# A change to a kernel

A Trainium2 kernel in Tile for eight cores. Each change is traced through the code before it is run; then its result is given, and at the end why.

## The inputs

From the reference program:

~~~python
D_MODEL = 1024
BATCH = 1
SEQ = 256
DEPTH = 1
DEC_BATCH = 1
DEC_SEQ = 512
PAST_LEN = 128
RET_HEADS = 8
RET_DK = 64
RET_DV = 64
RET_WIDTH = RET_HEADS * RET_DV
RET_CHUNK = 128
ROPE_BASE = 10000.0
HG_HEADS = 4
HG_DK = 128
HG_DV = 128
HG_KDIM = HG_HEADS * HG_DK
HG_WIDTH = HG_HEADS * HG_DV
HG_CHUNK = 64
HG_SUB = 8
D_FF = 2816
CONV_W = 3
EPS = 1e-6
IN_SPLITS = (RET_HEADS * RET_DK, RET_HEADS * RET_DK, RET_WIDTH, RET_WIDTH,
             HG_KDIM, HG_KDIM, HG_KDIM, HG_WIDTH, HG_WIDTH, D_MODEL, D_MODEL)
D_IN = 2 * RET_HEADS * RET_DK + 2 * RET_WIDTH + 3 * HG_KDIM + 2 * HG_WIDTH + 2 * D_MODEL
F32 = jnp.float32
kernel_name = "hybrid_retention_hgrn2_convffn_encoder"
_drawn_inputs = setup_float32
def setup_float32(seed: int = 0) -> dict:
    key = jax.random.key(0)
    ks = jax.random.split(key, 16)
    def dense(k, shape, fan_in):
        return jax.random.normal(k, shape, F32) * fan_in ** -0.5
    def gain(k, shape):
        return 1.0 + 0.02 * jax.random.normal(k, shape, F32)
    return {
        "x_prompt": jax.random.normal(ks[0], (BATCH, SEQ, D_MODEL), F32),
        "x_sample": jax.random.normal(ks[1], (DEC_BATCH, DEC_SEQ, D_MODEL), F32),
        "w_in": dense(ks[2], (DEPTH, D_MODEL, D_IN), D_MODEL),
        "lower_bounds": 0.1 * jax.random.normal(ks[3], (DEPTH + 1, 2, HG_KDIM), F32),
        "w_ret_norm": gain(ks[4], (DEPTH, RET_WIDTH)),
        "w_hg_norm": gain(ks[5], (DEPTH, HG_WIDTH)),
        "w_ret_up": dense(ks[6], (DEPTH, RET_WIDTH, D_MODEL), RET_WIDTH),
        "w_hg_up": dense(ks[7], (DEPTH, HG_WIDTH, D_MODEL), HG_WIDTH),
        "w_out": dense(ks[8], (DEPTH, D_MODEL, D_MODEL), D_MODEL),
        "norm_mix": gain(ks[9], (DEPTH, D_MODEL)),
        "norm_ffn": gain(ks[10], (DEPTH, D_MODEL)),
        "w_ffn_in": dense(ks[11], (DEPTH, D_MODEL, 2 * D_FF), D_MODEL),
        "conv_w": dense(ks[12], (DEPTH, CONV_W, D_FF), CONV_W),
        "conv_b": 0.01 * jax.random.normal(ks[13], (DEPTH, D_FF), F32),
        "w_ffn_down": dense(ks[14], (DEPTH, D_FF, D_MODEL), D_FF),
        "norm_final": gain(ks[15], (D_MODEL,)),
    }
def setup_float32(seed=0):
    import zlib
    import numpy as np
    out = dict(_drawn_inputs(seed))
    spreads = {}
    factors = {'lower_bounds': 8.0,
     'w_ret_norm': 28.754,
     'w_hg_norm': 27.09,
     'norm_mix': 3.305,
     'norm_ffn': 14.338,
     'conv_b': 39.736,
     'norm_final': 8.191}
    for name, (base, spread) in spreads.items():
        noise = np.random.default_rng([zlib.crc32(name.encode()), seed]).standard_normal(out[name].shape)
        drawn = base * np.exp(spread * noise) if base else spread * noise
        out[name] = jnp.asarray(drawn.astype(out[name].dtype))
    for name, factor in factors.items():
        out[name] = (out[name] * factor).astype(out[name].dtype)
    return out
def setup_inputs():
    return {k: jnp.asarray(v).astype(jnp.bfloat16) for k, v in setup_float32(0).items()}
~~~

## The kernel

This version passes the check below. Parts that the changes do not touch are left out, as marked.

~~~python
import ml_dtypes
import numpy as np
import concourse.bass as bass
from concourse import mybir
BF = mybir.dt.bfloat16
F32 = mybir.dt.float32
I32 = mybir.dt.int32
ALU = mybir.AluOpType
ACT = mybir.ActivationFunctionType
ALL = [list(range(8))]
EPS = 1e-6
EIGHT = ("core_a", "core_b", "hbm")
SMALL = (1, 2, 4, 8, 16, 32)
# ... lines 14 to 23 left out
def _tables():
    bf = ml_dtypes.bfloat16
    half = 32
    inv = 10000.0 ** (-np.arange(half, dtype=np.float64) / half)
    ang = inv[:, None] * np.arange(512, dtype=np.float64)[None, :]
    pos_cos = np.tile(np.cos(ang), (4, 1))
    pos_sin = np.tile(np.sin(ang), (4, 1))
    trig = np.stack(
# ... lines 32 to 37 left out
    perm = np.zeros((128, 128))
    for blk in (0, 64):
        for m in range(32):
            perm[blk + m + 32, blk + m] = -1.0
            perm[blk + m, blk + m + 32] = 1.0
    ident = np.eye(128)
    place = np.zeros((128, 2, 128))
    for p in range(64):
        for hf in range(2):
            place[p, hf, hf * 64 + p] = 1.0
            place[64 + p, hf, hf * 64 + p] = 1.0
    sel = np.zeros((128, 8, 12))
    bsel = np.zeros((12, 8, 128))
    for k in range(4):
        for hf in range(2):
            sel[64 * hf : 64 * hf + 64, k, 2 * k + hf] = 1.0 / 64
            bsel[2 * k + hf, k, 64 * hf : 64 * hf + 64] = 1.0
        sel[:, 4 + k, 8 + k] = 1.0 / 128
        bsel[8 + k, 4 + k, :] = 1.0
    mats = np.concatenate([perm, place[:, 0], place[:, 1], sel.reshape(128, 96)], axis=1)
    bsel = bsel.reshape(12, 1024)
# ... lines 59 to 67 left out
    masks = []
    for par in (1, 0):
        for s in SMALL:
            cols = a[(a // s) % 2 == par]
            x = a[:, None] ^ cols[None, :]
            masks.append(((x >= s) & (x < 2 * s)).astype(np.int32))
    masks = np.stack(masks, axis=1)
    masks = np.concatenate([masks, masks], axis=0)
    return trig.astype(bf), ident.astype(bf), mats.astype(bf), bsel.astype(bf), dec.astype(bf), masks
def kernel(tc, ins, outs):
# ... lines 78 to 85 left out
    V, S, G, PE, SP = nc.vector, nc.scalar, nc.gpsimd, nc.tensor, nc.sync
    w_in = ins["w_in"][0].rearrange("(k p) c -> p k c", p=128)
    w_ffn = ins["w_ffn_in"][0].rearrange("(k p) c -> p k c", p=128)
    from contextlib import ExitStack
    with ExitStack() as st:
        st.enter_context(tc.manual_schedule())
        cp = st.enter_context(tc.tile_pool(name="const", bufs=1))
# ... lines 93 to 102 stand in the diff
            return cp.tile(list(shape), dtype, name=name, tag=tag, bufs=bufs)
        warm = T([128, 1], F32, "warm")
        epsc = T([128, 1], F32, "epsc")
        xo = T([96, 1024], BF, "xo")
        SP.dma_start(out=xo[0:64, :], in_=ins["x_sample"][0])
        S.dma_start(out=xo[64:96, :], in_=ins["x_prompt"][0])
        identt = T([128, 128], BF, "identt")
        SP.dma_start(out=identt[:], in_=ident_d[:, :])
        ident = identt[:]
        V.memset(epsc[:], EPS)
        V.memset(warm[:], 1.0)
        S.activation(warm[:], warm[:], ACT.Sqrt)
        nm = T([128, 8], BF, "nm")
        SP.dma_start(out=nm[:], in_=ins["norm_mix"][0].rearrange("(k p) -> p k", p=128))
        pid = SP.partition_id()
        w_hf = T([128, 8, 128], BF, "w_hf")
        w_hq = T([128, 8, 128], BF, "w_hq")
        w_v = T([128, 8, 192], BF, "w_v")
        w_qk = T([128, 8, 128], BF, "w_qk")
        w_rg = T([128, 8, 128], BF, "w_rg")
        w_ga = T([128, 8, 128], BF, "w_ga")
        w_gb = T([128, 8, 128], BF, "w_gb")
        def col(off, n, mul):
            return w_in[:, :, bass.ds(pid * mul + off, n)]
# ... lines 127 to 133 stand in the diff
                out=lbt[d * 64 : d * 64 + 64, :],
                in_=ins["lower_bounds"][:, d, :].rearrange("l p -> p l"),
# ... lines 136 to 141 stand in the diff
            rs = T([96, 1], F32, tag + "_rs")
# ... lines 143 to 158 stand in the diff
            for q in range(2):
                V.tensor_tensor(dsts[2][:, 4 * q : 4 * q + 4, :], pts[q][:, :, 64:96], nw[:, 4 * q : 4 * q + 4].unsqueeze(2).to_broadcast([128, 4, 32]), ALU.mult)
        AG = "R p k f -> S p k (R f)"
        A2A = "R p S f -> S p R f"
        class Exchange:
# ... lines 164 to 168 left out
            def gather(self, i, src, pat):
                self.inc[i] = self.cc.remote_dma_broadcast_einops(self.outs[i][:], src[:], remote_sem=self.cc.sems[i], repeat=pat)
            def scatter(self, i, src, pat):
                self.inc[i] = self.cc.remote_dma_broadcast_einops(self.outs[i][:], src[:], remote_sem=self.cc.sems[i], rearrange=pat)
            def wait(self, i):
                self.cc.wait_inc(self.cc.sems[i], self.inc[i], acquire=[self.outs[i][:]])
            def close(self):
                self.cm.__exit__(None, None, None)
        def gather_rows(srcs, dsts):
            e = Exchange(dsts)
            for i in range(3):
                e.gather(i, srcs[i], AG)
            for i in range(3):
                e.wait(i)
            e.close()
# ... lines 184 to 195 stand in the diff
        SP.dma_start(out=w_v[:, :, 128:192], in_=col(1024, 64, 64))
        SP.dma_start(out=w_rg[:, :, 0:64], in_=col(1536, 64, 64))
        SP.dma_start(out=w_rg[:, :, 64:128], in_=col(4096, 64, 64))
        masks = T([128, 12, 32], I32, "masks")
        SP.dma_start(out=masks[:], in_=masks_d[:, :, :])
        SP.dma_start(out=w_qk[:, :, 0:64], in_=col(0, 64, 64))
        SP.dma_start(out=w_qk[:, :, 64:128], in_=col(512, 64, 64))
        gw = T([128, 1], BF, "gw")
        SP.dma_start(out=gw[0:64, :], in_=ins["w_ret_norm"][:, :].rearrange("o p -> p o"))
        SP.dma_start(out=gw[64:128, :], in_=ins["w_hg_norm"][:, :].rearrange("o p -> p o"))
        mats = T([128, 480], BF, "mats")
        SP.dma_start(out=mats[:], in_=mats_d[:, :])
        perm = mats[:, 0:128]
        place = [mats[:, 128:256], mats[:, 256:384]]
        sel = mats[:, 384:480].rearrange("p (k m) -> p k m", m=12)
        bselt = T([12, 1024], BF, "bsel")
        SP.dma_start(out=bselt[:], in_=bsel_d[:, :])
        bsel = bselt[:].rearrange("p (k m) -> p k m", m=128)
        trig = T([128, 2, 768], BF, "trig")
        SP.dma_start(out=trig[:], in_=trig_d[:, :, :])
        dec = T([128, 896], BF, "dec")
        SP.dma_start(out=dec[:], in_=dec_d[bass.ds(pid, 1), :, :].rearrange("o p m -> p (o m)"))
        SP.dma_start(out=w_ga[:], in_=col(4608, 128, 128))
        SP.dma_start(out=w_gb[:], in_=col(5632, 128, 128))
        w_up = T([128, 8, 1024], BF, "w_up", "w16a")
        w_ru, w_hu = w_up[:, 0:4, :], w_up[:, 4:8, :]
        w_o = T([128, 8, 1024], BF, "w_o", "w16b")
        nf = T([128, 8], BF, "nf")
        w_fu = T([128, 8, 352], BF, "w_fu")
        w_fv = T([128, 8, 352], BF, "w_fv")
        cw = T([128, 3, 3], BF, "cw")
        cb = T([128, 3], BF, "cb")
        nfin = T([96, 1024], BF, "nfin")
        wdv = ins["w_ffn_down"][0].rearrange("(R q) n -> q R n", R=8)
        w_d = {2: T([128, 8, 1024], BF, "w_d2", "w16c")}
        SP.dma_start(out=w_ru, in_=ins["w_ret_up"][0].rearrange("(k p) c -> p k c", p=128))
        SP.dma_start(out=w_hu, in_=ins["w_hg_up"][0].rearrange("(k p) c -> p k c", p=128))
        for q in range(2):
            SP.dma_start(out=w_o[:, 4 * q : 4 * q + 4, :], in_=ins["w_out"][0].rearrange("(k p) c -> p k c", p=128)[:, 4 * q : 4 * q + 4, :])
        SP.dma_start(out=nf[:], in_=ins["norm_ffn"][0].rearrange("(k p) -> p k", p=128))
        SP.dma_start(out=w_fu[:], in_=w_ffn[:, :, bass.ds(pid * 352, 352)])
        SP.dma_start(out=w_fv[:], in_=w_ffn[:, :, bass.ds(pid * 352 + 2816, 352)])
        for t in range(3):
            n = 128 if t < 2 else 96
            SP.dma_start(
# ... lines 241 to 243 left out
            SP.dma_start(
# ... lines 245 to 247 left out
        SP.dma_start(out=nfin[:], in_=ins["norm_final"][:].unsqueeze(0).to_broadcast([96, 1024]))
        for q in range(2):
            SP.dma_start(out=w_d[2][0:96, 4 * q : 4 * q + 4], in_=wdv[256:352, 4 * q : 4 * q + 4])
        def proj_s(p, w, c0, m, hs, q):
            for k in range(4):
# ... lines 253 to 275 stand in the diff
        low = T([128, 1], F32, "low")
        oml = T([128, 1], F32, "oml")
        noml = T([128, 1], F32, "noml")
        S.activation(low[:], lbd[:], ACT.Sigmoid)
# ... lines 280 to 292 stand in the diff
            Tf[s] = T([128, 768 // s], F32, f"tf{s}")
            tv = Tf[s // 2][:].rearrange("p (b two) -> p b two", two=2)
            V.tensor_tensor(Tf[s][:], tv[:, :, 0], tv[:, :, 1], ALU.mult)
        def spread(s):
            nb = 384 // s
# ... lines 298 to 313 stand in the diff
            base = A[p0:p1, c0 : c0 + 1]
            return bass.AP(base.tensor, base.offset, [base.ap[0], [640, 6], [1, n]])
        def ablk(t):
            return 512 * t if t < 4 else 640 * t - 128 * (t - 4)
        def halves(x, s, changed):
            b = x[:, 0, 0:1]
            nb = 768 // (2 * s)
# ... lines 321 to 332 stand in the diff
                    o = slice(hf * 64, hf * 64 + 64)
                    def part(a, slot, par):
# ... lines 335 to 348 stand in the diff
            for q in range(2):
                t = 2 * u + q
                for k in range(8):
                    lh = HS[k // 4][:, k % 4, t * 128 : (t + 1) * 128] if t < 4 else HP[:, k, (t - 4) * 128 : (t - 3) * 128]
# ... lines 353 to 367 stand in the diff
        def scores(t):
            w = 512 if t < 4 else 256
            q0 = 0 if t < 4 else 512
            jt = t if t < 4 else t - 4
            c0 = t * 512 if t < 4 else 2048 + (t - 4) * 256
            pc = sm("pc")
# ... lines 374 to 400 stand in the diff
                scores(t + 1)
                yield
# ... lines 403 to 429 stand in the diff
            PE.matmul(pl[0:64, t, :], lhsT=x[0:64, 1, c : c + 64], rhs=x[0:64, 0, c + 64 : c + 128], start=True, stop=True)
            PE.matmul(pl[64:128, t, :], lhsT=x[64:128, 0, c + 64 : c + 128], rhs=x[64:128, 1, c : c + 64], start=True, stop=True)
        S.copy(diag_ap(0, 64, 64, 64), pl[0:64])
        S.copy(diag_ap(64, 128, 0, 64), pl[64:128])
        next(fill, None)
        cur = 1 - cur
        x, xn = X[cur], X[1 - cur]
        V.tensor_scalar(xn[:, 0, 384:512], x[:, 0, 384:512], Tf[128][:, 2:3], None, ALU.mult)
# ... lines 438 to 467 stand in the diff
        RO = T([64, 8, 96], BF, "RO")
        ROr = T([64, 8, 96], BF, "ROr")
        OB = T([128, 8, 96], BF, "OB")
        OBr = T([128, 8, 96], BF, "OBr")
        GG = [T([128, 8, 96], BF, f"GG{i}") for i in range(2)]
# ... lines 473 to 505 stand in the diff
                PE.matmul(pp[:], lhsT=place[hf][a : a + 64, :], rhs=src[a : a + 64, hf::2, :], start=(hf == 0), stop=(hf == 1))
# ... lines 507 to 569 stand in the diff
        gather_rows(src2, [HS2[0], HS2[1], HP2])
        for t in range(2):
            w = T([128, 8, 1024], BF, f"w_d{t}", f"w16{'ab'[t]}")
            for q in range(2):
                G.tensor_copy(w[0:1, 4 * q, 0:1], HP2[0:1, 0, 0:1])
                SP.dma_start(out=w[:, 4 * q : 4 * q + 4], in_=wdv[t * 128 : t * 128 + 128, 4 * q : 4 * q + 4])
            w_d[t] = w
        cwf = T([128, 3, 3], F32, "cwf")
        cbf = T([128, 3], F32, "cbf")
        for t in range(3):
            n = 128 if t < 2 else 96
            G.tensor_copy(cwf[0:n, t, :], cw[0:n, t, :])
            G.tensor_copy(cbf[0:n, t : t + 1], cb[0:n, t : t + 1])
# ... lines 583 to 625 stand in the diff
                        stop=(t == 2 and r == 7),
                    )
        down((0, 1), 0)
# ... lines 629 to 647 stand in the diff
        e4.wait(0)
        e4.close()
        SP.dma_start(out=outs[1][0].rearrange("(r p) n -> p r n", p=64), in_=fin[0:64, :, :])
        S.dma_start(out=outs[0][0].rearrange("(r p) n -> p r n", p=32), in_=fin[64:96, :, :])
~~~

## The check

Each version is built for the chip and then run in the instruction-level simulator with its race detector on. The run must end, and the outputs must be finite and agree with the reference within bounds. A version can fail by a data race, a semaphore race, a deadlock, NaN or inf, wrong values, a read of memory that it has not written, or a refusal by the build. The simulator fills memory that was never written with NaN and refuses most reads of bytes that still belong to an earlier tile. Tile gives a tile its slot at its first write; tiles of one tag take their slots in the order in which the code first writes them, while other ready work may be reordered; a deadlock over slots is found when the kernel is built.

## Change 1, to the kernel above

~~~diff
--- before.py
+++ after.py
@@ -93,10 +93,9 @@
         ps = st.enter_context(
             tc.tile_pool(name="ps", bufs=1, space=bass.MemoryType.PSUM)
         )
-        def big(name="big"):
-            return ps.tile([128, 1024], F32, name=name, tag="big", bufs=2)
+        BUFS = {"pj": 4, "sm": 2, "plf": 2, "plb": 2}
         def sm(name="sm", shape=(128, 512), dtype=F32, tag="sm"):
-            return ps.tile(list(shape), dtype, name=name, tag=tag, bufs=2 if tag == "sm" else 1)
+            return ps.tile(list(shape), dtype, name=name, tag=tag, bufs=BUFS[tag])
         def T(shape, dtype=BF, name=None, tag=None, bufs=1):
             if tag is None:
                 return cp.tile(list(shape), dtype, name=name)
@@ -127,7 +126,7 @@
         SP.dma_start(out=w_hf[:, :, 0:64], in_=col(2560, 64, 64))
         SP.dma_start(out=w_hf[:, :, 64:128], in_=col(3072, 64, 64))
         SP.dma_start(out=w_hq[:, :, 0:64], in_=col(2048, 64, 64))
-        SP.dma_start(out=w_hq[:, :, 64:128], in_=col(2048, 64, 64))
+        G.tensor_copy(w_hq[:, :, 64:128], w_hq[:, :, 0:64])
         lbt = T([128, 2], BF, "lbt")
         for d in range(2):
             SP.dma_start(
@@ -136,6 +135,13 @@
             )
         g = T([128, 768], F32, "g")
         V.memset(g[:, 0:1], 1.0)
+        V.memset(g[:, 512:513], 1.0)
+        dummy = T([128, 512], BF, "dummy")
+        V.memset(dummy[:], 0.0)
+        def keep_warm(n):
+            p = sm("p_warm")
+            for _ in range(n):
+                PE.matmul(p[:], lhsT=dummy[:, 0:128], rhs=dummy[:], start=True, stop=True)
         def row_rs(ss2, tag):
             ss = T([96, 1], F32, tag + "_s1")
             V.tensor_tensor(ss[:], ss2[:, 0:1], ss2[:, 1:2], ALU.add)
@@ -143,16 +149,15 @@
             S.activation(rs[:], ss[:], ACT.Sqrt, bias=epsc[0:96, :], scale=1.0 / 1024)
             V.reciprocal(rs[:], rs[:])
             return rs
-        def norm_transpose(src, rs, nw, dsts, tag):
-            xs = T([96, 1024], BF, tag + "_xs", "xs", 1)
-            V.tensor_scalar(xs[:, 0:512], src[:, 0:512], rs[:], None, ALU.mult)
-            S.activation(xs[:, 512:1024], src[:, 512:1024], ACT.Copy, scale=rs[:])
+        def norm_transpose(halves_, rs, nw, dsts, tag):
+            xs = [T([96, 512], BF, f"{tag}_xs{q}", f"xs{q}", 1) for q in range(2)]
+            V.tensor_scalar(xs[0][:], halves_[0], rs[:], None, ALU.mult)
+            S.activation(xs[1][:], halves_[1], ACT.Copy, scale=rs[:])
             pts = []
             for q in range(2):
                 pt = sm("pt", (128, 4, 96), BF)
                 for k in range(4):
-                    kk = 4 * q + k
-                    PE.transpose(pt[:, k, :], xs[:, kk * 128 : (kk + 1) * 128], ident[0:96, 0:96])
+                    PE.transpose(pt[:, k, :], xs[q][:, k * 128 : (k + 1) * 128], ident[0:96, 0:96])
                 pts.append(pt)
             for q in range(2):
                 V.tensor_tensor(dsts[q][:], pts[q][:, :, 0:64], nw[:, 4 * q : 4 * q + 4].unsqueeze(2).to_broadcast([128, 4, 64]), ALU.mult)
@@ -184,12 +189,14 @@
         src1 = [T([128, 4, 64], BF, "hsa"), T([128, 4, 64], BF, "hsb"), T([128, 8, 32], BF, "hp")]
         HS = [T([128, 4, 512], BF, "HSa", "HSa"), T([128, 4, 512], BF, "HSb", "HSb")]
         HP = T([128, 8, 256], BF, "HP", "HP")
-        sq1 = T([96, 1024], BF, "n1_sq", "sq", 1)
+        keep_warm(8)
+        sq1 = [T([96, 512], BF, f"n1_sq{q}", f"sq{q}", 1) for q in range(2)]
         ss1 = T([96, 2], F32, "n1_ss")
-        S.activation(sq1[:, 0:512], xo[:, 0:512], ACT.Square, accum_out=ss1[:, 0:1])
-        V.scalar_tensor_tensor(sq1[:, 512:1024], xo[:, 512:1024], 1.0, xo[:, 512:1024], ALU.mult, ALU.mult, accum_out=ss1[:, 1:2])
+        S.activation(sq1[0][:], xo[:, 0:512], ACT.Square, accum_out=ss1[:, 0:1])
+        V.scalar_tensor_tensor(sq1[1][:], xo[:, 512:1024], 1.0, xo[:, 512:1024], ALU.mult, ALU.mult, accum_out=ss1[:, 1:2])
         rs1 = row_rs(ss1, "n1")
-        norm_transpose(xo, rs1, nm, src1, "n1")
+        norm_transpose([xo[:, 0:512], xo[:, 512:1024]], rs1, nm, src1, "n1")
+        keep_warm(9)
         gather_rows(src1, [HS[0], HS[1], HP])
         G.tensor_copy(w_v[0:1, 0, 0:1], HS[1][0:1, 0, 0:1])
         SP.dma_start(out=w_v[:, :, 0:128], in_=w_in[:, :, bass.ds((pid // 2) * 128 + 3584, 128)])
@@ -253,23 +260,25 @@
                 PE.matmul(p[0:m, 0:512], lhsT=w[:, 4 * q + k, c0 : c0 + m], rhs=hs[q][:, k, :], start=(q == 0 and k == 0), stop=(q == 1 and k == 3))
         def proj_p(p, w, c0, m, hp):
             for k in range(8):
-                PE.matmul(p[0:m, 512:768], lhsT=w[:, k, c0 : c0 + m], rhs=hp[:, k, :], start=(k == 0), stop=(k == 7))
-        def proj(w, c0, m, hs, hp, name):
-            p = big(name)
-            proj_s(p, w, c0, m, hs, 0)
-            proj_s(p, w, c0, m, hs, 1)
-            proj_p(p, w, c0, m, hp)
-            return p
+                PE.matmul(p[0:m, 0:256], lhsT=w[:, k, c0 : c0 + m], rhs=hp[:, k, :], start=(k == 0), stop=(k == 7))
+        def proj(w, c0, m, hs, hp, name, tag="pj"):
+            pS, pP = sm(name + "s", tag=tag), sm(name + "p", tag=tag)
+            proj_s(pS, w, c0, m, hs, 0)
+            proj_s(pS, w, c0, m, hs, 1)
+            proj_p(pP, w, c0, m, hp)
+            return pS, pP
         def proj2(ws, names, hs, hp):
-            ps_ = [big(n) for n in names]
+            pS = [sm(n + "s", tag="pj") for n in names]
+            pP = [sm(n + "p", tag="pj") for n in names]
             for q in range(2):
-                for p, (w, c0, m) in zip(ps_, ws):
+                for p, (w, c0, m) in zip(pS, ws):
                     proj_s(p, w, c0, m, hs, q)
-            for p, (w, c0, m) in zip(ps_, ws):
+            for p, (w, c0, m) in zip(pP, ws):
                 proj_p(p, w, c0, m, hp)
-            return ps_
-        def rows(ap, sample):
-            return ap[:, 0:512].rearrange("p (r f) -> p r f", f=64) if sample else ap[:, 512:768].rearrange("p (r f) -> p r f", f=32)
+            return list(zip(pS, pP))
+        SEG = ((0, 512, 64), (512, 256, 32))
+        def rows(ap, f):
+            return ap.rearrange("p (r f) -> p r f", f=f)
         S.activation(warm[:], warm[:], ACT.Sigmoid)
         lbd = T([128, 1], F32, "lbd")
         V.tensor_tensor(lbd[:], lbt[:, 0:1], lbt[:, 1:2], ALU.subtract)
@@ -280,13 +289,19 @@
         S.activation(oml[:], lbd[:], ACT.Sigmoid, scale=-1.0)
         V.tensor_scalar(noml[:], oml[:], -1.0, None, ALU.mult)
         p_f, p_q = proj2([(w_hf, 0, 128), (w_hq, 0, 128)], ["p_hf", "p_hq"], HS, HP)
-        sig = T([128, 768], F32, "sig", "f3k", 5)
-        qs = T([128, 768], F32, "qs", "f3k", 5)
-        S.activation(sig[:], p_f[:, 0:768], ACT.Sigmoid)
-        S.activation(qs[:], p_q[:, 0:768], ACT.Sigmoid)
-        V.tensor_scalar(g[0:64, :], sig[0:64, :], oml[0:64, :], low[0:64, :], ALU.mult, ALU.add)
-        V.tensor_scalar(g[64:128, 1:768], sig[64:128, 0:767], oml[64:128, :], low[64:128, :], ALU.mult, ALU.add)
-        V.memset(g[64:128, 512:513], 1.0)
+        sig = [T([128, n], F32, f"sig{i}", f"sig{i}") for i, (_, n, _) in enumerate(SEG)]
+        qs = [T([128, n], F32, f"qs{i}", f"qs{i}") for i, (_, n, _) in enumerate(SEG)]
+        Q0 = T([128, 768], BF, "Q0")
+        X = [T([128, 2, 768], BF, "XA"), T([128, 2, 768], BF, "XB")]
+        for i, (r0, n, _) in enumerate(SEG):
+            S.activation(sig[i][:], p_f[i][:, 0:n], ACT.Sigmoid)
+            S.activation(qs[i][:], p_q[i][:, 0:n], ACT.Sigmoid)
+            S.activation(Q0[64:128, r0 : r0 + n], sig[i][64:128, :], ACT.Identity, bias=oml[64:128, :], scale=noml[64:128, :])
+            G.tensor_scalar(X[0][0:64, 1, r0 : r0 + n], sig[i][0:64, :], noml[0:64, :], oml[0:64, :], ALU.mult, ALU.add)
+            V.tensor_scalar(g[0:64, r0 : r0 + n], sig[i][0:64, :], oml[0:64, :], low[0:64, :], ALU.mult, ALU.add)
+            V.tensor_scalar(g[64:128, r0 + 1 : r0 + n], sig[i][64:128, 0 : n - 1], oml[64:128, :], low[64:128, :], ALU.mult, ALU.add)
+            V.tensor_tensor(Q0[0:64, r0 : r0 + n], p_q[i][0:64, 0:n], qs[i][0:64, :], ALU.mult)
+            V.tensor_tensor(X[0][64:128, 1, r0 : r0 + n], p_q[i][64:128, 0:n], qs[i][64:128, :], ALU.mult)
         Tf = {1: g}
         Tx = {}
         def total(s):
@@ -298,16 +313,10 @@
             Tx[s] = T([128, 2, nb, s], BF, f"tx{s % 3}", f"tx{s % 3}", 2)
             tb = Tf[s][:, 0:1]
             G.tensor_copy(Tx[s][:], bass.AP(tb.tensor, tb.offset, [tb.ap[0], [1, 2], [2, nb], [0, s]]))
-        Q0 = T([128, 768], BF, "Q0")
-        X = [T([128, 2, 768], BF, "XA"), T([128, 2, 768], BF, "XB")]
         spread(1)
+        V.tensor_tensor(X[0][:, 0, :], Q0[:], g[:], ALU.mult)
         total(2)
         spread(2)
-        S.activation(Q0[64:128, :], sig[64:128, :], ACT.Identity, bias=oml[64:128, :], scale=noml[64:128, :])
-        S.activation(X[0][0:64, 1, :], sig[0:64, :], ACT.Identity, bias=oml[0:64, :], scale=noml[0:64, :])
-        V.tensor_tensor(Q0[0:64, :], p_q[0:64, 0:768], qs[0:64, :], ALU.mult)
-        V.tensor_tensor(X[0][64:128, 1, :], p_q[64:128, 0:768], qs[64:128, :], ALU.mult)
-        V.tensor_tensor(X[0][:, 0, :], Q0[:], g[:], ALU.mult)
         C64 = T([128, 6, 64], BF, "C64")
         A = T([128, 3328], BF, "A", "A")
         def diag_ap(p0, p1, c0, n):
@@ -321,12 +330,9 @@
             if changed:
                 return bass.AP(b.tensor, b.offset + s, [b.ap[0], [768 - s, 2], [2 * s, nb], [1, s]])
             return bass.AP(b.tensor, b.offset, [b.ap[0], [768 + s, 2], [2 * s, nb], [1, s]])
-        def update(x, xn, s):
-            V.tensor_tensor(halves(xn, s, True), halves(x, s, True), Tx[s][:], ALU.mult)
-            V.tensor_copy(halves(xn, s, False), halves(x, s, False))
-        def small(x, s):
-            pf = sm("plf", (128, 6, 32), F32, "plf")
-            pb = sm("plb", (128, 6, 32), F32, "plb")
+        def level_matmuls(x, s):
+            pf = sm("plf", (128, 256), F32, "plf")[:, 0:192].rearrange("p (t i) -> p t i", t=6)
+            pb = sm("plb", (128, 256), F32, "plb")[:, 0:192].rearrange("p (t i) -> p t i", t=6)
             for t in range(6):
                 for hf in range(2):
                     c = t * 128 + hf * 64
@@ -335,14 +341,14 @@
                         return x[a : a + 64, slot, c : c + 64].rearrange("p (b two i) -> p b two i", two=2, i=s)[:, :, par, :]
                     PE.matmul(pf[o, t, :].rearrange("p (b i) -> p b i", i=s), lhsT=x[0:64, 1, c : c + 64], rhs=part(0, 0, 1), start=True, stop=True)
                     PE.matmul(pb[o, t, :].rearrange("p (b i) -> p b i", i=s), lhsT=x[64:128, 0, c : c + 64], rhs=part(64, 1, 0), start=True, stop=True)
-            cv = C64[:].rearrange("p t (b two i) -> p t b two i", two=2, i=s)
-            i0 = SMALL.index(s)
-            for pp, par, mi in ((pf, 1, i0), (pb, 0, 6 + i0)):
-                V.copy_predicated(
-                    cv[:, :, :, par, :],
-                    masks[:, mi : mi + 1, :].to_broadcast([128, 6, 32]).rearrange("p t (b i) -> p t b i", i=s),
-                    pp[:].rearrange("p t (b i) -> p t b i", i=s),
-                )
+            return pf, pb
+        def keep_scores(pp, s, par):
+            mi = SMALL.index(s) + (0 if par else 6)
+            V.copy_predicated(
+                C64[:].rearrange("p t (b two i) -> p t b two i", two=2, i=s)[:, :, :, par, :],
+                masks[:, mi : mi + 1, :].to_broadcast([128, 6, 32]).rearrange("p t (b i) -> p t b i", i=s),
+                pp.rearrange("p t (b i) -> p t b i", i=s),
+            )
         vb = T([128, 6, 192], BF, "vb")
         def values(u):
             pv = sm("pv", (128, 2, 192), F32)
@@ -353,15 +359,10 @@
                     PE.matmul(pv[:, q, :], lhsT=lh, rhs=w_v[:, k, :], start=(k == 0), stop=(k == 7))
             S.copy(vb[:, 2 * u : 2 * u + 2, :], pv[:])
         GT = T([128, 8, 96], BF, "GT")
-        def head_gates():
-            p = proj(w_rg, 0, 128, HS, HP, "p_rg")
-            gsig = T([128, 768], F32, "gsig", "f3k", 5)
-            S.activation(gsig[:], p[:, 0:768], ACT.Sigmoid)
-            return p, gsig
         def gate_out(p, gsig):
-            for sample in (True, False):
-                f0, f1 = (0, 64) if sample else (64, 96)
-                V.scalar_tensor_tensor(GT[:, :, f0:f1], rows(p, sample), gw[:], rows(gsig[:], sample), ALU.mult, ALU.mult)
+            for i, (r0, n, f) in enumerate(SEG):
+                f0 = 0 if i == 0 else 64
+                V.scalar_tensor_tensor(GT[:, :, f0 : f0 + f], rows(p[i][:, 0:n], f), gw[:], rows(gsig[i][:], f), ALU.mult, ALU.mult)
         AR = T([128, 2560], BF, "AR", "AR")
         kT = T([64, 768], BF, "kT")
         qT = T([64, 768], BF, "qT")
@@ -374,27 +375,37 @@
             PE.matmul(pc[:, 0:w], lhsT=kT[:, t * 128 : (t + 1) * 128], rhs=qT[:, q0 : q0 + w], start=True, stop=True)
             V.tensor_tensor(AR[:, c0 : c0 + w], pc[:, 0:w], dec[:, 384 - 128 * jt : 384 - 128 * jt + w], ALU.mult)
         def filler():
-            gate_out(*rg)
-            values(2)
+            pS, pP = sm("p_rgs", tag="pj"), sm("p_rgp", tag="pj")
+            proj_s(pS, w_rg, 0, 128, HS, 0)
             yield
-            p = big("p_qk")
-            proj_s(p, w_qk, 0, 128, HS, 0)
-            proj_s(p, w_qk, 0, 128, HS, 1)
+            proj_s(pS, w_rg, 0, 128, HS, 1)
             yield
-            proj_p(p, w_qk, 0, 128, HP)
+            proj_p(pP, w_rg, 0, 128, HP)
+            gsig = [T([128, n], F32, f"gsig{i}", f"sig{i}") for i, (_, n, _) in enumerate(SEG)]
+            for i, (_, n, _) in enumerate(SEG):
+                S.activation(gsig[i][:], (pS, pP)[i][:, 0:n], ACT.Sigmoid)
+            yield
+            qS, qP = sm("p_qks", tag="pj"), sm("p_qkp", tag="pj")
+            proj_s(qS, w_qk, 0, 128, HS, 0)
+            gate_out((pS, pP), gsig)
+            yield
+            proj_s(qS, w_qk, 0, 128, HS, 1)
+            yield
+            proj_p(qP, w_qk, 0, 128, HP)
             qk = T([128, 768], BF, "qk")
-            S.copy(qk[:], p[:, 0:768])
-            yield
-            pr = big("p_rot")
-            PE.matmul(pr[:, 0:512], lhsT=perm, rhs=qk[:, 0:512], start=True, stop=True)
-            PE.matmul(pr[:, 512:768], lhsT=perm, rhs=qk[:, 512:768], start=True, stop=True)
+            S.copy(qk[:, 0:512], qS[:])
+            S.copy(qk[:, 512:768], qP[:, 0:256])
             r1 = T([128, 768], BF, "r1")
             r2 = T([128, 768], BF, "r2")
-            V.tensor_tensor(r1[:], p[:, 0:768], trig[:, 0, :], ALU.mult)
+            V.tensor_tensor(r2[:], qk[:], trig[:, 1, :], ALU.mult)
+            V.tensor_tensor(r1[:], qk[:], trig[:, 0, :], ALU.mult)
             yield
-            V.tensor_tensor(r2[:], pr[:, 0:768], trig[:, 1, :], ALU.mult)
-            V.tensor_tensor(kT[:], r1[64:128, :], r2[64:128, :], ALU.add)
-            V.tensor_tensor(qT[:], r1[0:64, :], r2[0:64, :], ALU.add)
+            for r0, n, _ in SEG:
+                pr = sm("p_rot")
+                PE.matmul(pr[:, 0:n], lhsT=perm, rhs=r2[:, r0 : r0 + n], start=True, stop=False)
+                PE.matmul(pr[:, 0:n], lhsT=ident, rhs=r1[:, r0 : r0 + n], start=False, stop=True)
+                S.copy(kT[:, r0 : r0 + n], pr[64:128, 0:n])
+                S.copy(qT[:, r0 : r0 + n], pr[0:64, 0:n])
             yield
             for t in (0, 2, 4):
                 scores(t)
@@ -403,27 +414,39 @@
         fill = filler()
         values(0)
         values(1)
-        rg = head_gates()
         pl = sm("pl", (128, 6, 64), F32)
         for t in range(6):
             for hf in range(2):
                 c = t * 128 + hf * 64
                 PE.matmul(pl[hf * 64 : hf * 64 + 64, t, :], lhsT=X[0][:, 1, c : c + 64], rhs=Q0[:, c : c + 64], start=True, stop=True)
         S.copy(C64[:], pl[:])
+        values(2)
         cur = 0
+        prev = None
         for s in SMALL:
-            update(X[cur], X[1 - cur], s)
-            small(X[cur], s)
-            if 2 * s < 128:
+            x, xn = X[cur], X[1 - cur]
+            pf, pb = level_matmuls(x, s)
+            V.tensor_tensor(halves(xn, s, True), halves(x, s, True), Tx[s][:], ALU.mult)
+            if prev:
+                keep_scores(prev[1], prev[0], 1)
+            V.tensor_copy(halves(xn, s, False), halves(x, s, False))
+            if prev:
+                keep_scores(prev[2], prev[0], 0)
+            prev = (s, pf, pb)
+            if 4 * s <= 128:
                 total(4 * s)
-                if 4 * s < 128:
-                    spread(4 * s)
+            if 4 * s < 128:
+                spread(4 * s)
             next(fill, None)
             cur = 1 - cur
-        S.copy(diag_ap(0, 64, 0, 64), C64[0:64])
-        S.copy(diag_ap(64, 128, 64, 64), C64[64:128])
-        x = X[cur]
-        update(x, X[1 - cur], 64)
+        for hf in range(2):
+            S.copy(diag_ap(64 * hf, 64 * hf + 64, 64 * hf, 64), C64[64 * hf : 64 * hf + 64])
+            for a, pp in ((0, pf), (32, pb)):
+                p0 = 64 * hf + a
+                S.copy(diag_ap(p0, p0 + 32, 64 * hf + 32 - a, 32), pp[p0 : p0 + 32])
+        x, xn = X[cur], X[1 - cur]
+        V.tensor_tensor(halves(xn, 64, True), halves(x, 64, True), Tx[64][:], ALU.mult)
+        S.copy(halves(xn, 64, False), halves(x, 64, False))
         pl = sm("pl", (128, 6, 64), F32)
         for t in range(6):
             c = t * 128
@@ -438,30 +461,32 @@
         V.tensor_scalar(xn[:, 1, 0:128], x[:, 1, 0:128], Tf[128][:, 1:2], None, ALU.mult)
         S.copy(xn[:, 0, 256:384], x[:, 0, 256:384])
         S.copy(xn[:, 1, 128:256], x[:, 1, 128:256])
-        pb = big("p128")
+        pbs = [sm("p128", tag="pj") for _ in range(2)]
         for t in range(6):
-            dst = pb[:, 512 * (t % 2) + 128 * (t // 2) : 512 * (t % 2) + 128 * (t // 2) + 128]
+            dst = pbs[t % 2][:, 128 * (t // 2) : 128 * (t // 2) + 128]
             if t % 2 == 0:
                 PE.matmul(dst, lhsT=x[0:64, 1, t * 128 : (t + 1) * 128], rhs=x[0:64, 0, (t + 1) * 128 : (t + 2) * 128], start=True, stop=True)
             else:
                 PE.matmul(dst, lhsT=x[64:128, 0, t * 128 : (t + 1) * 128], rhs=x[64:128, 1, (t - 1) * 128 : t * 128], start=True, stop=True)
         ab = A[:, 0:1]
-        S.copy(
-            bass.AP(ab.tensor, ab.offset + 128, [ab.ap[0], [1280, 3], [384, 2], [1, 128]]),
-            pb[:].rearrange("p (q u i) -> p u q i", u=4, q=2)[:, 0:3],
-        )
+        for q in range(2):
+            S.copy(
+                bass.AP(ab.tensor, ab.offset + 128 + 384 * q, [ab.ap[0], [1280, 3], [1, 128]]),
+                pbs[q][:, 0:384].rearrange("p (u i) -> p u i", u=3),
+            )
         next(fill, None)
-        pb = big("p256")
+        pbs = [sm("p256", tag="pj") for _ in range(2)]
         for t in range(4):
-            dst = pb[:, t * 256 : (t + 1) * 256]
+            dst = pbs[t // 2][:, (t % 2) * 256 : (t % 2 + 1) * 256]
             if t < 2:
                 PE.matmul(dst, lhsT=xn[0:64, 1, t * 128 : (t + 1) * 128], rhs=xn[0:64, 0, 256:512], start=True, stop=True)
             else:
                 PE.matmul(dst, lhsT=xn[64:128, 0, t * 128 : (t + 1) * 128], rhs=xn[64:128, 1, 0:256], start=True, stop=True)
-        S.copy(
-            bass.AP(ab.tensor, ab.offset + 256, [ab.ap[0], [768, 2], [512, 2], [1, 256]]),
-            pb[:].rearrange("p (w q i) -> p w q i", w=2, q=2),
-        )
+        for w in range(2):
+            S.copy(
+                bass.AP(ab.tensor, ab.offset + 256 + 768 * w, [ab.ap[0], [512, 2], [1, 256]]),
+                pbs[w][:].rearrange("p (q i) -> p q i", q=2),
+            )
         for _ in fill:
             pass
         GTr = T([128, 8, 96], BF, "GTr")
@@ -473,33 +498,31 @@
         GGr = [T([128, 8, 96], BF, f"GGr{i}") for i in range(2)]
         e1 = Exchange([GTr, OBr, ROr, GGr[0], GGr[1]])
         e1.scatter(0, GT, A2A)
-        po = big("p_ohg")
+        pS, pP = sm("p_hgs", tag="pj"), sm("p_hgp", tag="pj")
         for t in range(4):
-            PE.matmul(po[:, 0:512], lhsT=vb[:, t, 0:128], rhs=A[:, ablk(t) : ablk(t) + 512], start=(t == 0), stop=(t == 3))
+            PE.matmul(pS[:], lhsT=vb[:, t, 0:128], rhs=A[:, ablk(t) : ablk(t) + 512], start=(t == 0), stop=(t == 3))
+        S.copy(OB[:, :, 0:64], rows(pS[:], 64))
         for t in range(4, 6):
-            PE.matmul(po[:, 512:768], lhsT=vb[:, t, 0:128], rhs=A[:, ablk(t) : ablk(t) + 256], start=(t == 4), stop=(t == 5))
-        S.copy(OB[:, :, 0:64], rows(po, True))
-        V.tensor_copy(OB[:, :, 64:96], rows(po, False))
+            PE.matmul(pP[:, 0:256], lhsT=vb[:, t, 0:128], rhs=A[:, ablk(t) : ablk(t) + 256], start=(t == 4), stop=(t == 5))
+        V.tensor_copy(OB[:, :, 64:96], rows(pP[:, 0:256], 32))
         e1.scatter(1, OB, A2A)
-        po = big("p_oret")
+        pS, pP = sm("p_rets", tag="pj"), sm("p_retp", tag="pj")
         for t in range(4):
-            PE.matmul(po[0:64, 0:512], lhsT=vb[:, t, 128:192], rhs=AR[:, t * 512 : (t + 1) * 512], start=(t == 0), stop=(t == 3))
+            PE.matmul(pS[0:64, :], lhsT=vb[:, t, 128:192], rhs=AR[:, t * 512 : (t + 1) * 512], start=(t == 0), stop=(t == 3))
+        S.copy(RO[:, :, 0:64], rows(pS[0:64, :], 64))
         for t in range(2):
-            PE.matmul(po[0:64, 512:768], lhsT=vb[:, 4 + t, 128:192], rhs=AR[:, 2048 + t * 256 : 2048 + (t + 1) * 256], start=(t == 0), stop=(t == 1))
-        S.copy(RO[:, :, 0:64], rows(po[0:64], True))
-        V.tensor_copy(RO[:, :, 64:96], rows(po[0:64], False))
+            PE.matmul(pP[0:64, 0:256], lhsT=vb[:, 4 + t, 128:192], rhs=AR[:, 2048 + t * 256 : 2048 + (t + 1) * 256], start=(t == 0), stop=(t == 1))
+        V.tensor_copy(RO[:, :, 64:96], rows(pP[0:64, 0:256], 32))
         e1.scatter(2, RO, A2A)
         for i in range(3):
             e1.wait(i)
-        for i, w in enumerate((w_ga, w_gb)):
+        def merge_gate(i, w):
             p = proj(w, 0, 128, HS, HP, "p_g")
-            for sample in (True, False):
-                f0, f1 = (0, 64) if sample else (64, 96)
-                S.activation(GG[i][:, :, f0:f1], rows(p, sample), ACT.Sigmoid)
+            for j, (_, n, f) in enumerate(SEG):
+                S.activation(GG[i][:, :, 64 * j : 64 * j + f], rows(p[j][:, 0:n], f), ACT.Sigmoid)
             e1.scatter(3 + i, GG[i], A2A)
             e1.wait(3 + i)
-        e1.close()
-        S.activation(warm[:], warm[:], ACT.Sqrt)
+        merge_gate(0, w_ga)
         def gather_heads(src, a, name, tag):
             pp = sm(name, (128, 4, 96), F32, tag)
             for hf in range(2):
@@ -507,63 +530,64 @@
             return pp
         osum = T([128, 4, 96], F32, "osum")
         V.tensor_tensor(osum[:], OBr[:, 0::2, :], OBr[:, 1::2, :], ALU.add)
-        osq = T([128, 8, 96], BF, "osq")
-        S.activation(osq[:, 4:8, :], osum[:], ACT.Square)
-        pgh = gather_heads(GTr, 64, "pgh", "plf")
+        osq = [T([128, 4, 96], BF, f"osq{i}") for i in range(2)]
+        S.activation(osq[1][:], osum[:], ACT.Square)
+        ppr = gather_heads(ROr, 0, "ppr", "sm")
+        pgr = gather_heads(GTr, 0, "pgr", "sm")
+        S.activation(osq[0][:], ppr[:], ACT.Square)
+        rgate = T([128, 4, 96], BF, "rgate")
+        S.copy(rgate[:], pgr[:])
+        org = T([128, 4, 96], F32, "org")
+        V.tensor_tensor(org[:], ppr[:], rgate[:], ALU.mult)
+        pgh = gather_heads(GTr, 64, "pgh", "sm")
         ohg = T([128, 4, 96], F32, "ohg")
         V.tensor_tensor(ohg[:], osum[:], pgh[:], ALU.mult)
-        ppr = gather_heads(ROr, 0, "ppr", "sm")
-        pgr = gather_heads(GTr, 0, "pgr", "plb")
-        rgate = T([128, 4, 96], BF, "rgate")
-        S.copy(rgate[:], pgr[:])
-        S.activation(osq[:, 0:4, :], ppr[:], ACT.Square)
-        org = T([128, 4, 96], F32, "org")
-        V.tensor_tensor(org[:], ppr[:], rgate[:], ALU.mult)
-        pss = sm("pss", (12, 96), F32, "plb")
+        pss = sm("pss", (128, 256), F32, "plb")
         for k in range(8):
-            PE.matmul(pss[:], lhsT=sel[:, k, :], rhs=osq[:, k, :], start=(k == 0), stop=(k == 7))
+            PE.matmul(pss[0:12, 0:96], lhsT=sel[:, k, :], rhs=osq[k // 4][:, k % 4, :], start=(k == 0), stop=(k == 7))
+        S.activation(warm[:], warm[:], ACT.Sqrt)
         rms = T([12, 96], F32, "rms")
-        S.activation(rms[:], pss[:], ACT.Sqrt, bias=epsc[0:12, :])
+        S.activation(rms[:], pss[0:12, 0:96], ACT.Sqrt, bias=epsc[0:12, :])
         V.reciprocal(rms[:], rms[:])
         irms = T([12, 96], BF, "irms")
         V.tensor_copy(irms[:], rms[:])
-        prb = big("prb")
-        for k in range(8):
-            c = 512 * (k // 4) + 96 * (k % 4)
-            PE.matmul(prb[:, c : c + 96], lhsT=bsel[:, k, :], rhs=irms[:], start=True, stop=True)
-        retT = T([128, 4, 96], BF, "retT")
-        hgo = T([128, 4, 96], BF, "hgo")
-        V.tensor_tensor(retT[:].rearrange("p h f -> p (h f)"), org[:].rearrange("p h f -> p (h f)"), prb[:, 0:384], ALU.mult)
-        V.tensor_tensor(hgo[:].rearrange("p h f -> p (h f)"), ohg[:].rearrange("p h f -> p (h f)"), prb[:, 512:896], ALU.mult)
-        m1 = T([128, 8, 96], F32, "m1", "f3k", 5)
-        m2 = T([128, 8, 96], F32, "m2", "f3k", 5)
-        mg = T([128, 8, 96], BF, "mg")
-        pus = []
-        for i, (w, r) in enumerate(((w_ru, retT), (w_hu, hgo))):
-            pu = big(f"p_u{i}")
-            for m in range(8):
-                c = (m // 4) * 512 + (m % 4) * 96
-                for k in range(4):
-                    PE.matmul(pu[:, c : c + 96], lhsT=w[:, k, m * 128 : (m + 1) * 128], rhs=r[:, k, :], start=(k == 0), stop=(k == 3))
-            pus.append(pu)
+        S.activation(warm[:], warm[:], ACT.Sigmoid)
+        merge_gate(1, w_gb)
+        e1.close()
+        S.activation(warm[:], warm[:], ACT.Sqrt)
+        ret_hg = [T([128, 4, 96], BF, n) for n in ("retT", "hgo")]
+        for i, o in enumerate((org, ohg)):
+            prb = sm("prb")
+            for k in range(4):
+                PE.matmul(prb[:, 96 * k : 96 * k + 96], lhsT=bsel[:, 4 * i + k, :], rhs=irms[:], start=True, stop=True)
+            V.tensor_tensor(ret_hg[i][:].rearrange("p h f -> p (h f)"), o[:].rearrange("p h f -> p (h f)"), prb[:, 0:384], ALU.mult)
+        m12 = [[T([128, 4, 96], BF, f"m{i}_{q}") for q in range(2)] for i in range(2)]
+        mg = [T([128, 4, 96], BF, f"mg{q}") for q in range(2)]
+        for i, w in enumerate((w_ru, w_hu)):
+            for q in range(2):
+                pu = sm("p_u", tag="pj")
+                for m in range(4):
+                    for k in range(4):
+                        PE.matmul(pu[:, 96 * m : 96 * m + 96], lhsT=w[:, k, (4 * q + m) * 128 : (4 * q + m + 1) * 128], rhs=ret_hg[i][:, k, :], start=(k == 0), stop=(k == 3))
+                V.tensor_tensor(m12[i][q][:].rearrange("p m f -> p (m f)"), pu[:, 0:384], GGr[i][:, 4 * q : 4 * q + 4, :].rearrange("p m f -> p (m f)"), ALU.mult)
+                if i == 1:
+                    V.tensor_tensor(mg[q][:], m12[0][q][:], m12[1][q][:], ALU.add)
+        h = [T([96, 512], F32, f"h{n}") for n in range(2)]
+        ss2 = T([96, 2], F32, "n2_ss")
+        pm = [sm("p_mix") for n in range(2)]
         for q in range(2):
-            sl = slice(4 * q, 4 * q + 4)
-            for i, m_ in enumerate((m1, m2)):
-                V.tensor_tensor(m_[:, sl, :], pus[i][:, 512 * q : 512 * q + 384].rearrange("p (m f) -> p m f", f=96), GGr[i][:, sl, :], ALU.mult)
-            V.tensor_tensor(mg[:, sl, :], m1[:, sl, :], m2[:, sl, :], ALU.add)
-        h = T([96, 1024], F32, "h")
-        sq2 = T([96, 1024], BF, "n2_sq", "sq", 1)
-        ss2 = T([96, 2], F32, "n2_ss")
+            for n in range(2):
+                for m in range(4):
+                    PE.matmul(pm[n][0:96, :], lhsT=mg[q][:, m, :], rhs=w_o[:, 4 * q + m, 512 * n : 512 * n + 512], start=(q == 0 and m == 0), stop=(q == 1 and m == 3))
         for n in range(2):
-            pm = sm("p_mix")
-            sl = slice(512 * n, 512 * n + 512)
-            for m in range(8):
-                PE.matmul(pm[0:96, :], lhsT=mg[:, m, :], rhs=w_o[:, m, sl], start=(m == 0), stop=(m == 7))
-            V.tensor_tensor(h[:, sl], pm[0:96, :], xo[:, sl], ALU.add)
-            S.activation(sq2[:, sl], h[:, sl], ACT.Square, accum_out=ss2[:, n : n + 1])
+            sq2 = T([96, 512], BF, f"n2_sq{n}", f"sq{n}", 1)
+            V.tensor_tensor(h[n][:], pm[n][0:96, :], xo[:, 512 * n : 512 * n + 512], ALU.add)
+            S.activation(sq2[:], h[n][:], ACT.Square, accum_out=ss2[:, n : n + 1])
         src2 = [T([128, 4, 64], BF, "hsa2"), T([128, 4, 64], BF, "hsb2"), T([128, 8, 32], BF, "hp2")]
         rs2 = row_rs(ss2, "n2")
-        norm_transpose(h, rs2, nf, src2, "n2")
+        keep_warm(12)
+        norm_transpose([h[0][:], h[1][:]], rs2, nf, src2, "n2")
+        keep_warm(14)
         S.activation(warm[:], warm[:], ACT.Gelu_apprx_tanh)
         HS2 = [T([128, 4, 512], BF, "HSa2", "HSa"), T([128, 4, 512], BF, "HSb2", "HSb")]
         HP2 = T([128, 8, 256], BF, "HP2", "HP")
@@ -583,43 +607,53 @@
         acr = [T([128 if t < 2 else 96, 8, 96], BF, f"acr{t}") for t in range(3)]
         e3 = Exchange(acr)
         gl = []
-        def conv_gelu(t, pS, pP):
+        def conv(t, p):
             n = 128 if t < 2 else 96
-            a = T([128, 768], F32, f"a{t}", "f3k", 5)
-            for p, c0, w in ((pS, 0, 512), (pP, 512, 256)):
-                S.activation(a[0:n, c0 : c0 + w], p[0:n, 0:w], ACT.Identity, bias=cbf[0:n, t : t + 1], scale=cwf[0:n, t, 1:2])
-                V.scalar_tensor_tensor(a[0:n, c0 + 1 : c0 + w], p[0:n, 0 : w - 1], cwf[0:n, t, 0:1], a[0:n, c0 + 1 : c0 + w], ALU.mult, ALU.add)
-                V.scalar_tensor_tensor(a[0:n, c0 : c0 + w - 1], p[0:n, 1:w], cwf[0:n, t, 2:3], a[0:n, c0 : c0 + w - 1], ALU.mult, ALU.add)
-            ge = T([128, 768], BF, f"ge{t}")
-            S.activation(ge[0:n, :], a[0:n, :], ACT.Gelu_apprx_tanh)
+            res = []
+            for i, (_, w, _) in enumerate(SEG):
+                a = T([128, w], F32, f"a{t}_{i}", f"{('sig', 'qs', 'a')[t]}{i}")
+                S.activation(a[0:n, :], p[i][0:n, 0:w], ACT.Identity, bias=cbf[0:n, t : t + 1], scale=cwf[0:n, t, 1:2])
+                V.scalar_tensor_tensor(a[0:n, 1:w], p[i][0:n, 0 : w - 1], cwf[0:n, t, 0:1], a[0:n, 1:w], ALU.mult, ALU.add)
+                V.scalar_tensor_tensor(a[0:n, 0 : w - 1], p[i][0:n, 1:w], cwf[0:n, t, 2:3], a[0:n, 0 : w - 1], ALU.mult, ALU.add)
+                res.append(a)
+            return res
+        def gelu(t, a):
+            n = 128 if t < 2 else 96
+            ge = []
+            for i, (_, w, _) in enumerate(SEG):
+                o = T([128, w], BF, f"ge{t}_{i}")
+                S.activation(o[0:n, :], a[i][0:n, :], ACT.Gelu_apprx_tanh)
+                ge.append(o)
             gl.append(ge)
+        def mult_v(t, tag):
+            n = 128 if t < 2 else 96
+            p = proj(w_fv, t * 128, n, HS2, HP2, "p_v", tag)
+            ac = T([n, 8, 96], BF, f"ac{t}")
+            for i, (_, w, f) in enumerate(SEG):
+                V.tensor_tensor(ac[:, :, 64 * i : 64 * i + f], rows(gl[t][i][0:n, :], f), rows(p[i][0:n, 0:w], f), ALU.mult)
+            e3.scatter(t, ac, A2A)
         pu = proj2([(w_fu, 0, 128), (w_fu, 128, 128)], ["p_u0", "p_u1"], HS2, HP2)
-        for t in range(2):
-            conv_gelu(t, pu[t][:, 0:512], pu[t][:, 512:768])
-        uS, uP = sm("p_u2s"), sm("p_u2p")
-        for k in range(8):
-            PE.matmul(uS[0:96, :], lhsT=w_fu[:, k, 256:352], rhs=HS2[k // 4][:, k % 4, :], start=(k == 0), stop=(k == 7))
-        for k in range(8):
-            PE.matmul(uP[0:96, 0:256], lhsT=w_fu[:, k, 256:352], rhs=HP2[:, k, :], start=(k == 0), stop=(k == 7))
-        conv_gelu(2, uS, uP)
-        for t in range(3):
-            n = 128 if t < 2 else 96
-            p = proj(w_fv, t * 128, n, HS2, HP2, "p_v")
-            ac = T([n, 8, 96], BF, f"ac{t}")
-            V.tensor_tensor(ac[:, :, 0:64], rows(gl[t][0:n], True), rows(p[0:n], True), ALU.mult)
-            V.tensor_tensor(ac[:, :, 64:96], rows(gl[t][0:n], False), rows(p[0:n], False), ALU.mult)
-            e3.scatter(t, ac, A2A)
+        a0 = conv(0, pu[0])
+        a1 = conv(1, pu[1])
+        gelu(0, a0)
+        pu2 = proj(w_fu, 256, 96, HS2, HP2, "p_u2", "sm")
+        gelu(1, a1)
+        a2 = conv(2, pu2)
+        mult_v(0, "pj")
+        gelu(2, a2)
+        mult_v(1, "pj")
+        mult_v(2, "sm")
         for t in range(3):
             e3.wait(t)
         e3.close()
         S.activation(warm[:], warm[:], ACT.Sqrt)
-        pd = big("p_dn")
+        pd = [sm("p_dn", tag="pj") for _ in range(2)]
         def down(ts, c):
             for t in ts:
                 n = 128 if t < 2 else 96
                 for r in range(8):
                     PE.matmul(
-                        pd[0:96, 512 * c : 512 * c + 512],
+                        pd[c][0:96, :],
                         lhsT=acr[t][:, r, :],
                         rhs=w_d[t][0:n, r, 512 * c : 512 * c + 512],
                         start=(t == 0 and r == 0),
@@ -629,19 +663,18 @@
         down((0, 1), 1)
         down((2,), 0)
         down((2,), 1)
-        y = T([96, 1024], F32, "y", "A")
-        z = T([96, 1024], BF, "z", "AR")
-        yj = T([96, 1024], BF, "yj", "sq", 1)
+        y = [T([96, 512], F32, f"y{c}", ("sig0", "qs0")[c]) for c in range(2)]
+        z = [T([96, 512], BF, f"z{c}") for c in range(2)]
         yss = T([96, 2], F32, "yss")
         for c in range(2):
-            sl = slice(512 * c, 512 * c + 512)
-            V.tensor_tensor(y[:, sl], pd[0:96, sl], h[:, sl], ALU.add)
-            S.activation(yj[:, sl], y[:, sl], ACT.Square, accum_out=yss[:, c : c + 1])
-            V.tensor_tensor(z[:, sl], y[:, sl], nfin[:, sl], ALU.mult)
+            yj = T([96, 512], BF, f"yj{c}", f"sq{c}", 1)
+            V.tensor_tensor(y[c][:], pd[c][0:96, :], h[c][:], ALU.add)
+            S.activation(yj[:], y[c][:], ACT.Square, accum_out=yss[:, c : c + 1])
+            V.tensor_tensor(z[c][:], y[c][:], nfin[:, 512 * c : 512 * c + 512], ALU.mult)
         yrs = row_rs(yss, "n3")
-        yo = T([96, 1024], BF, "yo", "xs", 1)
-        V.tensor_scalar(yo[:, 0:640], z[:, 0:640], yrs[:], None, ALU.mult)
-        S.activation(yo[:, 640:1024], z[:, 640:1024], ACT.Copy, scale=yrs[:])
+        yo = T([96, 1024], BF, "yo", "AR")
+        V.tensor_scalar(yo[:, 0:512], z[0][:], yrs[:], None, ALU.mult)
+        S.activation(yo[:, 512:1024], z[1][:], ACT.Copy, scale=yrs[:])
         fin = T([96, 8, 1024], BF, "fin", "w16a")
         e4 = Exchange([fin])
         e4.gather(0, yo, "R p n -> S p R n")
~~~

### Trace

1. The diff, in order.
- Pools: `big` (2 × 4 KiB) goes. `BUFS` gives `pj` 4, `sm` 2, `plf` 2, `plb` 2.
- Loads: half of `w_hq` becomes a GpSimd copy; column 512 of `g` gets an early memset; `dummy` and `keep_warm` are new.
- Norms: `xs` and `sq` split into halves.
- Projections: (sample, prompt) pairs in `pj`; `rows` takes a width.
- Gates and scores: per-segment `sig`/`qs`; `Q0` and `X[0]` written earlier; `small` splits into `level_matmuls` and a delayed `keep_scores`.
- Filler: head gate and rotation rebuilt; p128 and p256 split in two.
- Merge: `merge_gate(1)` moves below the statistics; `osq`, `mg`, `h` split.
- FFN and tail: `conv`, `gelu`, `mult_v` interleaved; `y`, `z`, `yo` get new tags.

2. PSUM total. `pj` is 4 × 2048 = 8192 B, `sm` 4096 B. The `plf` and `plb` tiles are `(128, 256)` F32, 1024 B, two each: 2048 + 2048. The sum is 16384 B, exactly the eight banks the Trainium skill's PSUM page gives. Does every user of those tags stay at 1024 B? `pss` is now `(128, 256)`, and the 1536 B tiles `pgh` and `pgr` have moved to `sm`, so yes. If every slot is rounded to a bank, the count is 4 + 2 + 2 + 2 = 10 and the build refuses. Whether the rounding falls on each slot or on the tag's region is not printed. This stays the largest open risk.

3. With two 1 KiB slots in one bank, at s=2 PE writes `pf` slot 1 while `keep_scores(prev[1], 1, 1)` reads slot 0. The skill's PSUM page makes simultaneous access to one bank and quadrant an error, so something has to order the pair. Tile generates bank-level dependencies. That orders the two, provided its tracking reaches two tiles of one bank. `start=True` clears bits over the bank, but every level matmul is a complete group, so no partial sum is lost.

4. Slots in the level loop. At s=1, pf and pb take slot 0 and `prev` is empty. At s=2 they take slot 1, and slot 0 is read by `keep_scores`. At s=4 they need slot 0, whose reads were issued at s=2. At s=32 the level-16 scores are kept and `prev` becomes level 32. After the loop ACT reads the last `pf, pb`. There is no cycle.

5. Is level 32 still applied? The masks keep `32 <= key ^ query < 64`. `pf` holds queries 32 to 63, so keys 0 to 31 are valid; a=0 copies those rows to column `64*hf + 32`. `pb` holds queries 0 to 31 and keys 32 to 63; a=32 copies them to column `64*hf`. Both follow the C64 copy on the same engine, and Tile tracks the overlapping writes. Values match.

6. Totals and spreads. `total(4 * s)` still runs for s up to 32 and `spread(4 * s)` up to s=16, so Tx[64] and Tf[128] exist. Tx[4s] shares the tag of Tx[s] with two buffers: s=4 makes Tx[16], needing Tx[1], whose reader was issued at s=1.

7. `g` for segment 0, backward half: columns 1 to 511 come from `sig[0][64:128, 0:511]`. Segment 1 writes 513 to 767 from `sig[1]` columns 0 to 254. Columns 0 and 512 hold 1.0 from the memsets. The forward half is overwritten fully. No unwritten byte reaches `total(2)`.

8. `Q0` halves: ACT writes 64:128, V writes 0:64. `X[0][:, 1]` halves: G and V. `X[0][:, 0]` is written after both segments. G's operands, `sig`, `noml`, `oml` and X, are all SBUF, so GpSimd's PSUM ban is not touched. `noml*sig + oml` equals the removed ACT expression.

9. `w_hq[:, :, 64:128]` is copied from a half that a DMA writes first; both loads took the same column block, so the bytes agree. Tile tracks the copy against PE's read.

10. `keep_warm` writes an `sm` tile nobody reads. `dummy` is zeroed beforehand. Order is p_warm, pt0, pt1, p_warm; the second warm tile follows V's reads of a pt. For n2, p_warm needs a `p_mix` bank, and `rs2` already depends on those reads. Closed.

11. `pj` rotation. `proj2` writes pS0, pS1, pP0, pP1. The filler's four tiles reuse them after the sigmoids and products. p128 needs two banks: `gate_out` and the ACT sigmoids have read p_rg. p256, p_hg, p_ret and p_g have their readers issued first. In the FFN, p_u0 and p_u1 fill four; `mult_v(0, "pj")` follows `conv(0)`, `mult_v(1)` follows `conv(1)`, and `mult_v(2, "sm")` follows `conv(2)`. Each wait points backwards.

12. Rotation: formerly `perm(qk)*sin`, now `perm(qk*sin) + ident(qk*cos)`. `perm` exchanges m with m+32 inside a 64-row block, and `np.tile(np.sin(ang), (4, 1))` gives both rows one sine. The construction of `trig` around that is partly left out; a factor constant per 64-row block would also commute. The group is `start=True, stop=False`, then `start=False, stop=True`, within one `sm` bank. `qT` and `kT` take rows 0:64 and 64:128 as before.

13. p128: even t lands at `128 + 1280u`, odd t at `512 + 1280u`, the old `384*q` term. p256: `256 + 768w + 512q`, with w = t // 2. Each read covers only written columns, 384 and 512.

14. `e1` has five slots: 0 to 2 waited first, 3 inside `merge_gate(0)`, 4 inside `merge_gate(1)`, then close. Every core runs the same order, and `GGr[1]` is first read after that wait. The Exchange constructor is left out, but `wait` names its own semaphore.

15. Merge: `pgh` is the third `sm` tile; the `ppr` and `pgr` readers are issued before it. `osq[k // 4][:, k % 4]` keeps retention at 0 to 3 and HGRN2 at 4 to 7. `mg[q]` holds blocks 4q to 4q+3, matching `w_o[:, 4 * q + m]`. The two `pm` groups alternate but sit in separate `sm` banks. `m12` drops to bf16, a small rounding.

16. SBUF: `f3k` freed 15360 B. Added are sig, qs and a at 9216, dummy 1024, z 2048 and m12 3072, totalling 15360. The other splits keep their sums. `yo` on `AR` and `y` on sig0/qs0 fit, after their last readers.

17. Weighing: indices, values, slots and waits close. The riskiest access is PE's write to a second `plf` slot beside V's read of the first. It closes on Tile's bank dependencies and on the 16384 B sum in step 2. If that sum is rounded per slot, the build would refuse; if the bank order fails, a conflict follows. A pass is the likelier forecast, held with limited confidence.

Verdict before the run: it passes the check (chance of passing: 57 in 100).

### Result

The version was refused by the build.

~~~text
ValueError: Not enough space for pool "ps" with 20 kb per partition, max_allocated=0 in MemoryType.PSUM. There was 8 banks left
Pool allocated at kernel.py:105
~~~

## Trying a fix

Step 2 named it: its count of 10 slots, one bank each, is the message's 20 kb in `ps` against 8 banks. Each of `plf` and `plb` must fit one bank; alternating halves of one lasting tile per tag keep the delayed `keep_scores`.

~~~diff
--- before.py
+++ after.py
@@ -94,5 +94,5 @@
             tc.tile_pool(name="ps", bufs=1, space=bass.MemoryType.PSUM)
         )
-        BUFS = {"pj": 4, "sm": 2, "plf": 2, "plb": 2}
+        BUFS = {"pj": 4, "sm": 2, "plf": 1, "plb": 1}
         def sm(name="sm", shape=(128, 512), dtype=F32, tag="sm"):
             return ps.tile(list(shape), dtype, name=name, tag=tag, bufs=BUFS[tag])
@@ -331,7 +331,10 @@
                 return bass.AP(b.tensor, b.offset + s, [b.ap[0], [768 - s, 2], [2 * s, nb], [1, s]])
             return bass.AP(b.tensor, b.offset, [b.ap[0], [768 + s, 2], [2 * s, nb], [1, s]])
+        plf = sm("plf", tag="plf")
+        plb = sm("plb", tag="plb")
         def level_matmuls(x, s):
-            pf = sm("plf", (128, 256), F32, "plf")[:, 0:192].rearrange("p (t i) -> p t i", t=6)
-            pb = sm("plb", (128, 256), F32, "plb")[:, 0:192].rearrange("p (t i) -> p t i", t=6)
+            h0 = 256 * (SMALL.index(s) % 2)
+            pf = plf[:, h0 : h0 + 192].rearrange("p (t i) -> p t i", t=6)
+            pb = plb[:, h0 : h0 + 192].rearrange("p (t i) -> p t i", t=6)
             for t in range(6):
                 for hf in range(2):
~~~

The pool now takes 4 + 2 + 1 + 1 = 8 banks. No slot changes hands inside the level loop, so the late reads cannot deadlock; level s=4 rewrites the half that level s=1 used, after its read. Forward and backward products stay in separate banks. `pss` takes the `plb` slot after the last copies. What remains is a fault that the refusal hid, such as SBUF space or a late slot wait, so a pass is likely but not sure. Chance of passing: 76 in 100.

The patched version passed the check.

The run confirms that eight banks suffice and that the refusal hid no second fault that the check finds; the patched version was not run on a chip. The patch cures the fault for the check. It gives up separate tiles per level: both halves share a bank, so Tile orders PE's writes against V's reads. "No slot changes hands inside the level loop" is true of `plf` and `plb`, but the filler's `pj` tiles do take over slots there. "Each of `plf` and `plb` must fit one bank" holds only while `pj` keeps four slots and `sm` two; what must fit is the sum of eight.

## Why change 1 failed

Tile pads every PSUM tile to whole banks, so each slot of a tag costs at least 2 KiB per partition, even for a 1024 B tile; the Trainium skill's PSUM page gives the bank size. Before the change, two 4 KiB `big` slots, two of `sm` and one each of `plf` and `plb` filled PSUM exactly. `pj` took over the four banks of `big`, which left no room to double the level tags.

On a chip. The build refuses this version, so no program exists and nothing reaches a chip.

The trace in hindsight. Step 2 went wrong. It added "2048 + 2048" for `plf` and `plb`, then formed the right count of banks and left it open as "not printed". Padding to one bank per PSUM tile is a Tile rule.

Step 3 built on the error: two slots of one tag never shared a bank, so its "two 1 KiB slots in one bank" did not exist in the failing version. The patched version does put two levels in one bank, as halves of one tile, and there Tile's bank-level order within a tensor applies. Step 17 repeated the 16384 B sum and ranked a pass above the refusal. The rotation algebra of step 12 is borne out, since the patched version keeps those lines and passes.

To carry over. When a change alters `bufs` or tags of a PSUM pool, count whole 2 KiB banks, one at least per slot whatever the tile's size, and compare with eight before looking at anything else.
